# A change to a kernel

A Trainium2 kernel in raw Bass. Each change is traced through the code before it is run; then its result is given, and at the end why.

## The inputs

From the reference program:

~~~python
D_MODEL = 1024
BATCH = 1
SEQ = 512
DEPTH = 1
DEC_BATCH = 8
DEC_SEQ = 4
PAST_LEN = 4096
PAGE_SIZE = 128
RET_HEADS = 4
RET_DK = 128
RET_DV = 128
GLA_HEADS = 4
GLA_DK = 64
GLA_DV = 128
GLA_GATE_RANK = 16
GLA_GATE_TAU = 16.0
D_FF = 2816
CONV_WIDTH = 3
CHUNK = 64
ROPE_BASE = 10000.0
EPS = 1e-6
SPLIT_SIZES = (RET_HEADS * RET_DK, RET_HEADS * RET_DK, RET_HEADS * RET_DV, RET_HEADS * RET_DV,
               GLA_HEADS * GLA_DK, GLA_HEADS * GLA_DK, GLA_HEADS * GLA_DV, GLA_HEADS * GLA_DV,
               GLA_GATE_RANK, D_MODEL, D_MODEL)
D_IN = (2 * RET_HEADS * RET_DK + 2 * RET_HEADS * RET_DV + 2 * GLA_HEADS * GLA_DK
        + 2 * GLA_HEADS * GLA_DV + GLA_GATE_RANK + 2 * D_MODEL)
kernel_name = 'hybrid_retention_gla_convffn_step'
_drawn_inputs = setup_inputs
def setup_inputs(seed: int = 0) -> dict:
    key = jax.random.key(seed)
    ks = jax.random.split(key, 24)
    f32 = jnp.float32
    def nrm(k, shape, scale):
        return jax.random.normal(k, shape, f32) * scale
    def gain(k, shape):
        return 1.0 + 0.02 * jax.random.normal(k, shape, f32)
    return {
        'x_prompt': nrm(ks[0], (BATCH, SEQ, D_MODEL), 1.0),
        'x_sample': nrm(ks[1], (DEC_BATCH, DEC_SEQ, D_MODEL), 1.0),
        'state_ret': nrm(ks[2], (DEPTH, DEC_BATCH, RET_HEADS, RET_DK, RET_DV), 0.3),
        'state_gla': nrm(ks[3], (DEPTH, DEC_BATCH, GLA_HEADS, GLA_DK, GLA_DV), 0.3),
        'cache_conv': nrm(ks[4], (DEPTH, DEC_BATCH, CONV_WIDTH - 1, D_FF), 1.0),
        'ln1': gain(ks[5], (DEPTH, D_MODEL)),
        'w_in': nrm(ks[6], (DEPTH, D_MODEL, D_IN), D_MODEL ** -0.5),
        'w_gate_up': nrm(ks[7], (DEPTH, GLA_GATE_RANK, GLA_HEADS * GLA_DK), GLA_GATE_RANK ** -0.5),
        'b_gate_up': nrm(ks[8], (DEPTH, GLA_HEADS * GLA_DK), 0.1),
        'g_ret': gain(ks[9], (DEPTH, RET_HEADS * RET_DV)),
        'g_gla': gain(ks[10], (DEPTH, GLA_HEADS * GLA_DV)),
        'w_ret_out': nrm(ks[11], (DEPTH, RET_HEADS * RET_DV, D_MODEL), (RET_HEADS * RET_DV) ** -0.5),
        'w_gla_out': nrm(ks[12], (DEPTH, GLA_HEADS * GLA_DV, D_MODEL), (GLA_HEADS * GLA_DV) ** -0.5),
        'w_o': nrm(ks[13], (DEPTH, D_MODEL, D_MODEL), D_MODEL ** -0.5),
        'ln2': gain(ks[14], (DEPTH, D_MODEL)),
        'w_up': nrm(ks[15], (DEPTH, D_MODEL, 2 * D_FF), D_MODEL ** -0.5),
        'conv_w': nrm(ks[16], (DEPTH, CONV_WIDTH, D_FF), CONV_WIDTH ** -0.5),
        'conv_b': nrm(ks[17], (DEPTH, D_FF), 0.02),
        'w_down': nrm(ks[18], (DEPTH, D_FF, D_MODEL), D_FF ** -0.5),
        'ln_f': gain(ks[19], (D_MODEL,)),
    }
def setup_inputs(seed=0):
    import zlib
    import numpy as np
    out = dict(_drawn_inputs(seed))
    spreads = {}
    factors = {'g_ret': 8.0, 'g_gla': 8.0, 'ln2': 2.74, 'conv_b': 5.473, 'ln_f': 2.84}
    for name, (base, spread) in spreads.items():
        noise = np.random.default_rng([zlib.crc32(name.encode()), seed]).standard_normal(out[name].shape)
        drawn = base * np.exp(spread * noise) if base else spread * noise
        out[name] = __import__('jax').numpy.asarray(drawn.astype(out[name].dtype))
    for name, factor in factors.items():
        out[name] = (out[name] * factor).astype(out[name].dtype)
    return out
~~~

## The kernel

This version passes the check below. Parts that the changes do not touch are left out, as marked.

~~~python
from contextlib import ExitStack
import numpy as np
import concourse.bass as bass
from concourse import mybir
F32 = mybir.dt.float32
F32R = mybir.dt.float32r
U32 = mybir.dt.uint32
ALU = mybir.AluOpType
ACT = mybir.ActivationFunctionType
P = 128
D_MODEL, SEQ, DEC_BATCH, DEC_SEQ, PAST_LEN = 1024, 512, 8, 4, 4096
HEADS, RET_DK, DV, GLA_DK, RANK = 4, 128, 128, 64, 16
D_FF, CONV_WIDTH, CHUNK, EPS = 2816, 3, 64, 1e-6
NS = DEC_BATCH * DEC_SEQ
NT = SEQ + NS
HALF = NT // 2
NJ = SEQ // P
NC = SEQ // CHUNK
KD = D_MODEL // P
KF = D_FF // P
UC = 256
# ... lines 22 to 25 left out
HEAD_UNITS = [("gq", GQ), ("gk", GK), ("ga", GA), ("gv", GV), ("gv", GV + UC), ("rq", RQ), ("rq", RQ + UC),
              ("rk", RK), ("rk", RK + UC), ("rv", RV), ("rv", RV + UC), ("gg", GG), ("gg", GG + UC),
              ("rg", RG), ("rg", RG + UC)]
U_GATE = len(HEAD_UNITS)
# ... lines 30 to 36 stand in the diff
C2_DS, C2_QD, C2_TL, C2_TLS, C2_BM, C2_U, C2_U4, C2_N = 0, 128, 256, 272, 276, 284, 412, 444
def constants():
# ... lines 39 to 45 left out
    scale = RET_DK ** -0.5
# ... lines 47 to 70 left out
class Steps:
    def __init__(self, eng, sem):
        self.eng, self.sem, self.n, self.off = eng, sem, 0, 0
    def did(self, ins):
        ins.then_inc(self.sem, 1)
        self.n += 1
    def wait(self):
        self.eng.wait_ge(self.sem, self.off + self.n)
# ... lines 79 to 85 stand in the diff
    after = {
        (1, 0): [("vec",)], (1, 1): [("cache",)], (2, 1): [("sc",)], (3, 0): [("z",), ("zs",), ("la",)], (3, 1): [("v", 0)],
# ... lines 88 to 122 left out
def build(nc, A, O):
    USE = aux_uses()
# ... lines 125 to 127 left out
    T = NT * 4
    def at(name, shape, off, dt=F32):
        return nc.alloc_sbuf_tensor_at(name, shape, dt, offset=base + off)
    UB = KD * UC * 4
    raw = [at(f"raw{s}", [P, KD, UC], UB * s) for s in range(2)]
    whi = [at(f"whi{s}", [P, KD, UC], UB * (2 + s), F32R) for s in range(2)]
    wlo = [at(f"wlo{s}", [P, KD, UC], UB * (4 + s), F32R) for s in range(2)]
    o = 6 * UB
    resid = at("resid", [P, KD, NT], o)
# ... lines 137 to 145 stand in the diff
    o += (C1_N + NV) * 4
    rstd = at("rstd", [P, NT], o)
    rstd_col = at("rstd_col", [P, 8], o)
    R = o + T
# ... lines 150 to 204 left out
    pt = at("pt", [P, KF, 18], o)
# ... lines 206 to 217 left out
    rst = at("rst", [P, DV], vg_o + 6912)
    mhi = at("mhi", [P, KD, NT], R, F32R)
# ... lines 220 to 227 stand in the diff
    seqs = ext[:, 2 + SEQ:EXT].rearrange("p (b t) -> p b t", t=DEC_SEQ + 2)
    conv_seqs = cb[:, 2 + SEQ:EXT].rearrange("p (b t) -> p b t", t=DEC_SEQ + 2)[:, :, 0:DEC_SEQ]
# ... lines 230 to 236 stand in the diff
    ident = c1[:, C1_ID:C1_ID + P]
    ones = c1[:, C1_ONE:C1_ONE + P]
    eps = c1[:, C1_EPS:C1_EPS + 1]
    def vec(i):
        return vecs[:, i:i + 1]
    mm = ctx.enter_context(nc.psum_tensor("mm", [P, 4, 512], F32))
    ax = ctx.enter_context(nc.psum_tensor("ax", [P, 4, 512], F32))
    def slot(j):
        return mm[:, 2 * j:2 * j + 2, 0:HALF]
    def halves(t):
        return t.rearrange("p (a b) -> p a b", a=2)
    def bank(name, b):
        return ax[:, 2 * (USE[name] % 2) + b, :]
# ... lines 250 to 252 left out
    def sem(name):
        return ctx.enter_context(nc.semaphore(name))
    ln1_in = sem("ln1_in")
    c1_in, c2_in, vec_in, cache_in, rope_in, wg_in = map(sem, ("c1_in", "c2_in", "vec_in", "cache_in", "rope_in", "wg_in"))
    x_in = [sem(f"x_in{j}") for j in range(NJ + 1)]
    w0_in = [sem(f"w0_in{c}") for c in range(NJ)]
    landed = [sem(f"landed{s}") for s in range(2)]
    hi_ready, lo_ready = sem("hi_ready"), sem("lo_ready")
    hi0_part, lo0_part = sem("hi0_part"), sem("lo0_part")
    filled = [sem(f"filled{j}") for j in range(2)]
# ... lines 263 to 277 stand in the diff
    s0g_in, s0g_out, gst_out = map(sem, ("s0g_in", "s0g_out", "gst_out"))
# ... lines 279 to 286 left out
    rst_out = sem("rst_out")
# ... lines 288 to 301 stand in the diff
    FW = [n + 16 for n in F0]
    FU = [n + 4 for n in FW]
    FD = [n + KF for n in FU]
    def aux_wait_filled(eng, name):
        k = USE[name]
        eng.wait_ge(aux_filled[k % 2], k // 2 + 1)
    def aux_wait_drained(eng, name):
        k = USE[name]
        eng.wait_ge(aux_drained[k % 2], k // 2 + 1)
    def aux_take(eng, name):
        k = USE[name]
        if k >= 2:
            eng.wait_ge(aux_drained[k % 2], k // 2)
    def filled_sem(name):
        return aux_filled[USE[name] % 2]
    def drained_sem(name):
        return aux_drained[USE[name] % 2]
# ... lines 319 to 328 left out
        big, small = (vg, vgs) if h < HEADS else (vr, vrs)
# ... lines 330 to 332 left out
    def _(sp):
# ... lines 334 to 344 left out
        w_down = A["w_down"][0].rearrange("(k p) n -> p k n", p=P)
        w_ret = A["w_ret_out"][0].rearrange("(k p) n -> p k n", p=P)
        w_gla = A["w_gla_out"][0].rearrange("(k p) n -> p k n", p=P)
        def load(s, free, first, second, n1=4, n2=4):
            if free is not None:
                if not isinstance(free, int):
                    free = sp.snap(free)
                sp.wait_ge(lo_ready, free)
            sp.dma_start(raw[s][:, 0:n1, :], first).then_inc(landed[s], 16)
            sp.dma_start(raw[s][:, n1:n1 + n2, :], second).then_inc(landed[s], 16)
        def cols(w, c):
            return w[:, 0:4, bass.ds(c, UC)], w[:, 4:8, bass.ds(c, UC)]
        for u, (_, c) in enumerate(HEAD_UNITS[1:], 1):
# ... lines 358 to 369 left out
        with sp.Fori(1, 3) as it:
            for n in range(2):
                u = U_WO + n
                load(u % 2, it * 2 + (u - 3), *cols(w_o, it * 512 + (UC * n - 512)))
# ... lines 374 to 395 stand in the diff
        st = Steps(pool, pool_step)
        def spread(out, v3, v, h, ready, last_ready):
# ... lines 398 to 496 left out
        with pool.Fori(0, KF // 2) as i:
            for j in range(2):
# ... lines 499 to 502 left out
                pool.wait_ge(drained[j], i * 2 + FU[j] + 1)
                pool.wait_ge(ext_prev, t + 1)
                pool.tensor_copy(pt[:, bass.ds(t, 1), 0:2], ext[:, SEQ:SEQ + 2].unsqueeze(1)).then_inc(pool_step, 1)
                pool.tensor_copy(pt[:, bass.ds(t, 1), 2:18].rearrange("p o (b t) -> p o b t", t=2),
                                 seqs[:, :, DEC_SEQ:DEC_SEQ + 2].unsqueeze(1)).then_inc(ext_saved, 1)
# ... lines 508 to 513 stand in the diff
        pool.wait_ge(s0r_out[1], 32)
        pool.wait_ge(rst_out, 64)
    @block.scalar
    def _(act):
        st = Steps(act, act_step)
        def run(out, in_, func, done, **kw):
            return act.activation(out, in_, func, **kw).then_inc(done, 1)
        def hi(u, s, landed_count, slot_free=None):
            act.wait_ge(landed[s], landed_count - (32 if s == 0 else 0))
            if slot_free is not None:
                act.wait_ge(*slot_free)
            run(whi[s][:, :, :], raw[s][:, :, :], ACT.Copy, hi_ready)
# ... lines 526 to 528 left out
        def square(f, places):
            n = squares[0]
            if n > 1:
                act.wait_ge(acc_done, n - 1)
            run(places[n % 2][:, :], resid[:, f, :], ACT.Square, sq_done)
            squares[0] += 1
        squares = [0]
# ... lines 536 to 559 left out
                run(vecs[:, :], bank("vec", 0)[:, 0:NV], ACT.Copy, drained_sem("vec"))
# ... lines 561 to 691 left out
        with act.Fori(0, KF // 2) as i:
            for j in range(2):
# ... lines 694 to 696 left out
                if j == 1:
                    act.wait_ge(gelu_done, t)
                run(cb[:, 0:CONV], ext[:, 0:CONV], ACT.Identity, cb_first, scale=vecs[:, bass.ds(t + V_CW, 1)],
                    bias=vecs[:, bass.ds(t + V_CB, 1)])
                if j == 1:
# ... lines 702 to 781 stand in the diff
        act.dma_start(O[0][0].rearrange("(j p) d -> p j d", p=P)[:, j, :], y_nat[:, j, :]).then_inc(y_out_a, 16)
        act.wait_ge(y_out_a, 16)
    @block.vector
    def _(dve):
        st = Steps(dve, dve_step)
        def lo(u, s, count):
            dve.wait_ge(hi_ready, count)
            dve.tensor_tensor(wlo[s][:, :, :], raw[s][:, :, :], whi[s][:, :, :].bitcast(F32), ALU.subtract
                              ).then_inc(lo_ready, 1)
# ... lines 791 to 796 left out
        adds = [0]
        def add_square(out, places, first):
            n = adds[0]
            dve.wait_ge(sq_done, n + 1)
            if first:
                dve.tensor_copy(out[:, :], places[n % 2][:, :]).then_inc(acc_done, 1)
            else:
                dve.wait_ge(acc_done, n)
                dve.tensor_tensor(out[:, :], out[:, :], places[n % 2][:, :], ALU.add).then_inc(acc_done, 1)
            adds[0] += 1
# ... lines 807 to 1058 left out
        with dve.Fori(0, KF // 2) as i:
            st.off = i * 6
            for j in range(2):
# ... lines 1062 to 1077 left out
                dve.scalar_tensor_tensor(cb[:, 0:CONV], ext[:, 2:2 + CONV], vecs[:, bass.ds(t + (V_CW + 2 * KF), 1)],
                                         cb[:, 0:CONV], op0=ALU.mult, op1=ALU.add).then_inc(conv_done, 1)
            u = U_UP
            lo(u + 2, u % 2, i * 2 + (u + 3))
            for j in range(2):
# ... lines 1083 to 1119 stand in the diff
            if e == 0:
                ins.then_inc(last_rstd, 1)
            else:
# ... lines 1123 to 1141 stand in the diff
    def _(pe):
        def product(j, s, jj, ks, xh, xl, first=True, last=True, ready=None, banks=(0, 1)):
            for n, (kw, kx) in enumerate(ks):
# ... lines 1145 to 1147 left out
                wh, wl = whi[s][:, kw, c], wlo[s][:, kw, c]
                for m, (w, x) in enumerate(((wh, xh), (wh, xl), (wl, xh))):
                    for a in banks:
                        ins = pe.matmul(mm[:, 2 * j + a, 0:HALF], w, x[:, kx, HALF * a:HALF * (a + 1)],
# ... lines 1152 to 1154 left out
        def small(out, w, x, start=True, stop=True, done=None):
            ins = pe.matmul(out, w, x, start=start, stop=stop, skip_group_check=True)
            if done is not None:
                ins.then_inc(done, 1)
        def turn(out, in_, done=None):
            ins = pe.transpose(out, in_, ident[0:in_.shape[0], 0:in_.shape[0]])
            if done is not None:
                ins.then_inc(done, 1)
        def turn_tokens(name, src):
            aux_take(pe, name)
            for j in range(NJ):
                turn(bank(name, 0)[:, P * j:P * (j + 1)], src[:, P * j:P * (j + 1)])
            turn(bank(name, 1)[0:NS, 0:P], src[:, SEQ:NT], filled_sem(name))
# ... lines 1168 to 1220 left out
                turn(bank("vec", 0)[:, 0:NV], vrow[:, :], filled_sem("vec"))
# ... lines 1222 to 1391 left out
        def up(i, first=False):
# ... lines 1393 to 1397 left out
            for n in range(2):
                u = U_UP + n
                pe.wait_ge(lo_ready, i * 2 + (u + 1))
                for j in range(2):
                    pe.wait_ge(drained[j], i * 2 + (FU[j] + n))
                    product(j, u % 2, j, every, nhi, nlo, ready=ready if first and n == 0 and j == 0 else None
                            ).then_inc(filled[j], 1)
# ... lines 1405 to 1476 stand in the diff
OUTPUTS = [(1, SEQ, D_MODEL), (DEC_BATCH, DEC_SEQ, D_MODEL), (1, 1, HEADS, RET_DK, DV), (1, DEC_BATCH, HEADS, RET_DK, DV),
           (1, 1, HEADS, GLA_DK, DV), (1, DEC_BATCH, HEADS, GLA_DK, DV), (1, 1, CONV_WIDTH - 1, D_FF),
           (1, DEC_BATCH, CONV_WIDTH - 1, D_FF)]
# ... lines 1480 to 1492 left out
~~~

## The check

Each version is built for the chip and then run in the instruction-level simulator with its race detector on. The run must end, and the outputs must be finite and agree with the reference within bounds. A version can fail by a data race, a semaphore race, a deadlock, NaN or inf, wrong values, a read of memory that it has not written, or a refusal by the build. The simulator fills memory that was never written with NaN and refuses most reads of bytes that still belong to an earlier tile.

## Change 1, to the kernel above

~~~diff
--- before.py
+++ after.py
@@ -30,7 +30,9 @@
 U_WO = U_GATE + 12
 U_UP = U_WO + 4
 U_DOWN = U_UP + KF
-U_END = U_DOWN + 12
+KH = KF // 2
+MD = 4
+PARTS = 7 * MD
 V_LN1, V_LN2, V_LNF, V_GRET, V_GGLA, V_CW, V_CB = 0, 8, 16, 24, 28, 32, 32 + 3 * KF
 NV = V_CB + KF
 C1_ID, C1_ONE, C1_EPS, C1_N = 0, 128, 256, 264
@@ -79,7 +81,8 @@
 def aux_uses():
     names = ["ln1", ("x", NJ)] + [("x", j) for j in range(NJ)]
     names += [s[0] if len(s) == 1 and s[0] in ("rstd1", "vec", "cache") else s for s in middle_order() if s[0] in PSUM_STEPS]
-    names += ["rstd2"] + [("tail", i) for i in range(3)] + [("y", m) for m in range(KD - 2)] + [("ye", 0), ("ye", 1)]
+    names += ["rstd2"] + [("tail", i) for i in range(3)] + [("y", f) for f in range(MD)]
+    names += [("ya", 0), ("ya", 1)] + [("yb", f) for f in range(MD, KD)]
     return {n: k for k, n in enumerate(names)}
 PSUM_STEPS = ("rstd1", "vec", "cache", "v", "z", "zs", "b", "kt", "gs", "gt", "gu", "gx", "go", "gw", "gn", "rk", "rs0", "rs1", "ro", "rw", "rp", "rn")
 def middle_order():
@@ -137,9 +140,17 @@
     a0 = o + KD * T
     nhi = at("nhi", [P, KD, NT], a0, F32R)
     nlo = at("nlo", [P, KD, NT], a0 + KD * T, F32R)
-    y_nat = at("y_nat", [P, NJ, D_MODEL], a0)
-    y_smp = at("y_smp", [NS, D_MODEL], a0 + NJ * D_MODEL * 4)
-    tail_nat = at("tail_nat", [18, D_FF], a0 + (NJ + 1) * D_MODEL * 4)
+    y_nat = at("y_nat", [P, NJ, D_MODEL], 0)
+    AB = KH * P * 4
+    def part_of(t):
+        return t[:, :, :].rearrange("p k c -> p (k c)")[:, 0:KH * P].rearrange("p (k c) -> p k c", c=P)
+    chain = [part_of(raw[1]), part_of(raw[0])] + [at(f"chain{m}", [P, KH, P], a0 + (m - 2) * AB) for m in (2, 3)]
+    ring = [at(f"ring{i}", [P, KH, P], a0 + (2 + i) * AB) for i in range(3)]
+    dhi = [part_of(t) for t in whi]
+    dlo = [part_of(t) for t in wlo]
+    tail_nat = at("tail_nat", [P, 8 * P], a0 + 5 * AB)
+    y_smp = at("y_smp", [NS, D_MODEL], a0 + 5 * AB)
+    assert a0 + 5 * AB + D_MODEL * 4 + T <= a0 + 2 * KD * T
     o = a0 + 2 * KD * T
     c1 = at("c1", [P, C1_N], o)
     vecs = at("vecs", [P, NV], o + C1_N * 4)
@@ -220,8 +231,12 @@
     mlo = at("mlo", [P, KD, NT], R + KD * T, F32R)
     gsig = at("gsig", [P, 4, NT], vr_o)
     assert R + 2 * KD * T <= vr_o
-    ghi = at("ghi", [P, KF, NT], R, F32R)
-    glo = at("glo", [P, KF, NT], R + KF * T, F32R)
+    gact = at("gact", [P, KF, NT], R)
+    BB = KH * HALF * 4
+    bhi = [at(f"bhi{s}", [P, KH, HALF], R + KF * T + 2 * s * BB, F32R) for s in range(2)]
+    blo = [at(f"blo{s}", [P, KH, HALF], R + KF * T + (2 * s + 1) * BB, F32R) for s in range(2)]
+    first2 = at("first2", [P, KH, P], R + KF * T + 3 * BB)
+    finx = at("finx", [P, MD, 2 * P], R + KF * T + 2 * BB)
     f = R + 2 * KF * T
     ext = at("ext", [P, EXT], f)
     cb = at("cb", [P, EXT], f + 2272)
@@ -230,7 +245,7 @@
     gl = [at(f"gl{i}", [P, NT], f + 4544 + i * T) for i in range(2)]
     assert f + 4544 + 2 * T <= o
     facc = at("facc", [P, NT], f)
-    osq = [at("osq0", [P, NT], f + 3 * T), at("osq1", [P, NT], a0 + (NJ + 1) * D_MODEL * 4 + D_FF * 4)]
+    osq = [at("osq0", [P, NT], f + 3 * T), at("osq1", [P, NT], a0 + 5 * AB + D_MODEL * 4)]
     fin = [at(f"fin{i}", [P, NT], f + (1 + i) * T) for i in range(2)]
     ysil = [at(f"ysil{i}", [P, NT], C + i * T if i < HEADS else R + (8 + (2, 0, 3, 1)[i - HEADS]) * T)
             for i in range(2 * HEADS)]
@@ -263,15 +278,22 @@
     drained = [sem(f"drained{j}") for j in range(2)]
     aux_filled = [sem(f"aux_filled{j}") for j in range(2)]
     aux_drained = [sem(f"aux_drained{j}") for j in range(2)]
-    down_part = sem("down_part")
+    part_done, part_added = sem("part_done"), sem("part_added")
+    chain_in = [sem(f"chain_in{m}") for m in range(MD)]
+    chain_add = [sem(f"chain_add{m}") for m in range(MD)]
+    ring_in = [sem(f"ring_in{i}") for i in range(3)]
+    ring_add = [sem(f"ring_add{i}") for i in range(3)]
+    first2_in = sem("first2_in")
+    b_hi, b_lo, b_low, t_ready = map(sem, ("b_hi", "b_lo", "b_low", "t_ready"))
+    finx_ready = sem("finx_ready")
     act_step, dve_step, pool_step = sem("act_step"), sem("dve_step"), sem("pool_step")
     n_hi, n_lo = sem("n_hi"), sem("n_lo")
     x_kept = sem("x_kept")
     sq8_done, acc1_done = sem("sq8_done"), sem("acc1_done")
     sq_done, acc_done = sem("sq_done"), sem("acc_done")
     rstd_ready = sem("rstd_ready")
-    last_sq, last_fin, last_acc, last_sums, last_roots, last_rstd = map(
-        sem, ("last_sq", "last_fin", "last_acc", "last_sums", "last_roots", "last_rstd"))
+    last_sq, last_sums, last_roots, last_rstd = map(sem, ("last_sq", "last_sums", "last_roots", "last_rstd"))
+    finb_ready = sem("finb_ready")
     ones_row, masks_clear = sem("ones_row"), sem("masks_clear")
     z_abs, ln_done, la_ready = sem("z_abs"), sem("ln_done"), sem("la_ready")
     b_gap, decays, qkd_ready = sem("b_gap"), sem("decays"), sem("qkd_ready")
@@ -288,14 +310,38 @@
     silu_done, y_prod, y_hi, y_lo = map(sem, ("silu_done", "y_prod", "y_hi", "y_lo"))
     gate_done, m_sum, m_hi, m_lo = map(sem, ("gate_done", "m_sum", "m_hi", "m_lo"))
     ext_prev, ext_saved = sem("ext_prev"), sem("ext_saved")
-    cb_first, conv_done, gelu_done, gl_scaled, g_hi, g_lo = map(
-        sem, ("cb_first", "conv_done", "gelu_done", "gl_scaled", "g_hi", "g_lo"))
+    cb_first, conv_done, gelu_done, gl_scaled = map(sem, ("cb_first", "conv_done", "gelu_done", "gl_scaled"))
     fin_ready, conv_out, y_done, y_done_a, y_out, y_out_a = map(
         sem, ("fin_ready", "conv_out", "y_done", "y_done_a", "y_out", "y_out_a"))
     block = ctx.enter_context(nc.Block())
     HALVES = (slice(0, HALF), slice(HALF, NT))
     PAIR = (slice(0, GLA_DK), slice(GLA_DK, P))
-    LAST = (KD - 2, KD - 1)
+    LOWER, UPPER = slice(0, KH), slice(KH, KF)
+    PIECES = (slice(0, 4), slice(4, 8), slice(8, KH))
+    B_OF = ((LOWER, HALVES[1]), (LOWER, HALVES[1]), (LOWER, HALVES[0]), (LOWER, HALVES[1]),
+            (UPPER, HALVES[1]), (UPPER, HALVES[0]), (UPPER, HALVES[1]))
+    T_OF = {1: 0, 2: 3, 3: 6, 6: 9}
+    LOW = ((b_lo, KH), (b_lo, KH + 3), (b_lo, KH + 6), (b_low, 3), (b_low, 6), (b_lo, KH + 9), (b_lo, KH + 12))
+    SQUARES = ((16, 4, 0), (17, 5, 0), (18, 6, 0), (19, 7, 0), (20, 0, 1), (21, 1, 1), (21, 0, 0), (22, 2, 1), (22, 1, 0),
+               (23, 3, 1), (23, 2, 0), (24, 3, 0), (25, 4, 1), (25, 5, 1), (26, 6, 1))
+    def b_piece(p, i):
+        ks, t = B_OF[p]
+        return slice(ks.start + PIECES[i].start, ks.start + PIECES[i].stop), t
+    def ring_part(z):
+        return (4, 16, 24)[z // MD] + z % MD
+    def source(u):
+        p, m = divmod(u, MD)
+        if p in (1, 4, 6):
+            z = u - (4, 16, 24)[(1, 4, 6).index(p)] + MD * (1, 4, 6).index(p)
+            i, n = z % 3, 16 * (z // 3 + 1)
+            return ring[i], ((ring_add[i], n) if p == 1 else (ring_in[i], n))
+        if u == 2:
+            return first2, (first2_in, 16)
+        if p == 0:
+            return chain[m], (chain_in[m], 16)
+        return chain[m], (chain_add[m], 16 * (2, 3, 5).index(p) + 16)
+    def added(f, h):
+        return ((21 + f, 17 + f), (16, 21 + f))[f >= MD][h]
     def fills(j, u):
         return u + 1 if j == 1 or u < 2 else u
     F0 = [fills(j, U_GATE - 1) for j in range(2)]
@@ -374,22 +420,40 @@
         with sp.Fori(1, KF // 2 + 1) as it:
             load(U_UP % 2, it * 2 + (U_UP - 3), *cols(w_up, it * UC - UC))
             load((U_UP + 1) % 2, it * 2 + (U_UP - 2), *cols(w_up, it * UC + (D_FF - UC)))
-        with sp.Fori(1, 3) as it:
-            for n in range(6):
-                u, q, part = U_DOWN + n, n // 3, n % 3
-                c = bass.ds(it * 512 + (UC * q - 512), UC)
-                k0, n2 = 8 * part, 4 if part < 2 else 2
-                load(u % 2, it * 6 + (u - 7), w_down[:, k0:k0 + 4, c], w_down[:, k0 + 4:k0 + 4 + n2, c], 4, n2)
-        aux_wait_drained(sp, ("tail", 2))
-        sp.dma_start(O[6][0, 0], tail_nat[0:2, :]).then_inc(conv_out, 16)
-        sp.dma_start(O[7][0].rearrange("b r d -> (b r) d"), tail_nat[2:18, :]).then_inc(conv_out, 16)
+        def block(kh, mh, m):
+            return w_down[:, KH * kh:KH * (kh + 1), P * (MD * mh + m):P * (MD * mh + m + 1)]
+        for m in range(2):
+            w = block(0, 0, m)
+            sp.wait_ge(lo_ready, U_DOWN - 1 + m)
+            sp.dma_start(chain[m][:, 0:6, :], w[:, 0:6, :]).then_inc(landed[1 - m], 16)
+            sp.dma_start(chain[m][:, 6:KH, :], w[:, 6:KH, :]).then_inc(landed[1 - m], 16)
+        sp.dma_start(first2[:, :, :], block(0, 0, 2)).then_inc(first2_in, 16)
+        def ring_load(z):
+            if z >= 3:
+                sp.wait_ge(lo_ready, U_DOWN + ring_part(z - 3) + 1)
+            sp.dma_start(ring[z % 3][:, :, :], block(1, 0 if 4 <= z < 8 else 1, z % MD)).then_inc(ring_in[z % 3], 16)
+        for j in range(2):
+            sp.wait_ge(filled[j], FD[j])
+        sp.dma_start(chain[3][:, :, :], block(0, 0, 3)).then_inc(chain_in[3], 16)
+        ring_load(0)
+        sp.dma_start(chain[2][:, :, :], block(0, 0, 2)).then_inc(chain_in[2], 16)
+        ring_load(1)
+        ring_load(2)
+        for i in range(3):
+            aux_wait_drained(sp, ("tail", i))
+            c, r = slice(8 * P * i, min(8 * P * (i + 1), D_FF)), 32 * i
+            n = c.stop - c.start
+            sp.dma_start(O[6][0, 0][:, c], tail_nat[r:r + 2, 0:n]).then_inc(conv_out, 16)
+            sp.dma_start(O[7][0].rearrange("b r d -> (b r) d")[:, c], tail_nat[r + 2:r + 18, 0:n]).then_inc(conv_out, 16)
+        for z in range(3, 12):
+            ring_load(z)
         yp = O[0][0].rearrange("(j p) d -> p j d", p=P)
         for j in range(NJ - 1):
             sp.wait_ge(y_done, j + 1)
             sp.dma_start(yp[:, j, :], y_nat[:, j, :]).then_inc(y_out, 16)
         sp.wait_ge(y_done, NJ)
         sp.dma_start(O[1].rearrange("b t d -> (b t) d"), y_smp[:, :]).then_inc(y_out, 16)
-        sp.wait_ge(conv_out, 32)
+        sp.wait_ge(conv_out, 96)
         sp.wait_ge(y_out, 16 * NJ)
     @block.gpsimd
     def _(pool):
@@ -508,6 +572,68 @@
             for j in range(2):
                 pool.wait_ge(gelu_done, i * 2 + j + 1)
                 pool.tensor_tensor(gl[j][:, :], gl[j][:, :], rstd[:, :], ALU.mult).then_inc(gl_scaled, 1)
+        w_down = A["w_down"][0].rearrange("(k p) n -> p k n", p=P)
+        def add_block(dst, kh, mh, m, done):
+            pool.dma_start(dst[:, :, :], w_down[:, KH * kh:KH * (kh + 1), P * (MD * mh + m):P * (MD * mh + m + 1)],
+                           accum_op=ALU.add).then_inc(done, 16)
+        def chain_step(p, m):
+            if p == 0 and m == 2:
+                pool.wait_ge(chain_in[2], 16)
+            else:
+                pool.wait_ge(lo_ready, U_DOWN + MD * p + m + 1)
+            if p > 0:
+                pool.wait_ge(chain_add[m], 16 if p == 2 else 32)
+            add_block(chain[m], *{0: (0, 1), 2: (1, 1), 3: (1, 0)}[p], m, chain_add[m])
+        def ring_step(z):
+            pool.wait_ge(ring_in[z % 3], 16 * (z // 3 + 1))
+            add_block(ring[z % 3], 0, 1, z, ring_add[z % 3])
+        def combine(p, i, a, b, op):
+            n = T_OF[p] + i
+            if n > 0:
+                pool.wait_ge(t_ready, n)
+            c = PIECES[i]
+            a, b = (gact[:, ks.start + c.start:ks.start + c.stop, t] for ks, t in (a, b))
+            pool.tensor_tensor(gact[:, b_piece(p, i)[0], b_piece(p, i)[1]], a, b, op).then_inc(t_ready, 1)
+        def low_piece(p, i):
+            pool.wait_ge(b_hi, KH + 3 * (p - 1) + i + 1)
+            k, t = b_piece(p, i)
+            pool.tensor_tensor(blo[p % 2][:, PIECES[i], :], gact[:, k, t], bhi[p % 2][:, PIECES[i], :].bitcast(F32),
+                               ALU.subtract).then_inc(b_low, 1)
+            pool.wait_ge(b_low, 3 * (p - 3) + i + 1)
+        pool.wait_ge(b_lo, KH)
+        chain_step(0, 0)
+        for i in range(3):
+            combine(1, i, B_OF[2], B_OF[0], ALU.subtract)
+        chain_step(0, 1)
+        ring_step(0)
+        ring_step(1)
+        chain_step(0, 2)
+        ring_step(2)
+        for j in range(2):
+            pool.wait_ge(drained[j], FD[j])
+        combine(2, 0, B_OF[5], B_OF[2], ALU.subtract)
+        chain_step(0, 3)
+        combine(2, 1, B_OF[5], B_OF[2], ALU.subtract)
+        combine(2, 2, B_OF[5], B_OF[2], ALU.subtract)
+        ring_step(3)
+        for i in range(3):
+            pool.wait_ge(b_lo, KH + i + 1)
+            combine(3, i, B_OF[1], B_OF[5], ALU.subtract)
+        pool.wait_ge(t_ready, 9)
+        for p in (2, 3):
+            for i in range(3):
+                low_piece(p + 1, i)
+                chain_step(p, i)
+            chain_step(p, 3)
+        for i in range(3):
+            combine(6, i, B_OF[3], B_OF[4], ALU.add)
+        pool.wait_ge(t_ready, 12)
+        pool.wait_ge(part_done, 24)
+        for i in range(MD):
+            f = MD + i
+            pool.wait_ge(part_added, added(f, 0))
+            pool.tensor_scalar(finx[:, i, :], resid[:, f, 0:2 * P], vec(V_LNF + f), None, ALU.mult).then_inc(finx_ready, 1)
+            pool.wait_ge(finx_ready, i + 1)
         pool.wait_ge(gst_out, 32)
         pool.wait_ge(s0g_out, 32)
         pool.wait_ge(s0r_out[0], 32)
@@ -702,80 +828,104 @@
                     u = U_UP
                     hi(u + 2, u % 2, i * 32 + 32 * (u // 2 + 2), (filled[1], i * 2 + FU[1] + 1))
                 act.wait_ge(conv_done, t + 2)
+                act.wait_ge(drained[j], i * 2 + FU[j])
                 st.did(act.activation(gl[j][:, 0:SEQ], cb[:, 0:SEQ], ACT.Gelu))
                 run(gl[j][:, SEQ:NT].rearrange("p (b t) -> p b t", t=DEC_SEQ), conv_seqs, ACT.Gelu, gelu_done)
-            for j in range(2):
-                t = i * 2 + j
-                if j == 1:
-                    u = U_UP + 1
-                    hi(u + 2, u % 2, i * 32 + 32 * (u // 2 + 2), (filled[1], i * 2 + FU[1] + 2))
-                act.wait_ge(drained[j], i * 2 + FU[j] + 2)
-                run(ghi[:, bass.ds(t, 1), :].rearrange("p o t -> p (o t)"), gl[j][:, :], ACT.Copy, g_hi)
+            u = U_UP + 1
+            hi(u + 2, u % 2, i * 32 + 32 * (u // 2 + 2), (filled[1], i * 2 + FU[1] + 2))
+            act.wait_ge(drained[0], i * 2 + FU[0] + 2)
+            run(bhi[0][:, bass.ds(i, 1), :], gact[:, bass.ds(i, 1), HALVES[1]], ACT.Copy, b_hi)
         st.n += 2 * (KF // 2 - 1)
-        def tail_rows():
-            for i in range(3):
-                aux_wait_filled(act, ("tail", i))
-                t0, n = 8 * i, min(8, KF - 8 * i)
-                b = 2 * (USE[("tail", i)] % 2)
-                run(tail_nat[:, P * t0:P * (t0 + n)], ax[0:18, b:b + 2, :].rearrange("p a b -> p (a b)")[:, 0:P * n],
-                    ACT.Copy, drained_sem(("tail", i)))
-        def y_rows(*tiles):
-            for f in tiles:
-                aux_wait_filled(act, ("y", f))
-                st.did(act.activation(y_nat[:, :, P * f:P * (f + 1)], bank(("y", f), 0).rearrange("p (j c) -> p j c", j=NJ),
-                                      ACT.Copy))
-                run(y_smp[:, P * f:P * (f + 1)], bank(("y", f), 1)[0:NS, 0:P], ACT.Copy, drained_sem(("y", f)))
-        for q in range(4):
-            for part in range(3):
-                u = U_DOWN + 3 * q + part
-                if part == 2 and q < 3:
-                    for j in range(2):
-                        f = 2 * q + j
-                        act.wait_ge(drained[j], FD[j] + q + 1)
-                        if f >= 2:
-                            aux_wait_filled(act, ("y", f - 2))
-                        run(fin[j][:, :], resid[:, f, :], ACT.Copy, fin_ready, scale=vec(V_LNF + f))
-                        square(f, osq)
-                if (q, part) == (0, 0):
-                    tail_rows()
-                if u + 2 < U_END:
-                    after = ((down_part, 2 * q + 1), (down_part, 2 * q + 2), (filled[1], FD[1] + q + 1))[part]
-                    hi(u + 2, u % 2, 32 * (u // 2 + 2), after)
-                if part == 0 and q > 0:
-                    y_rows(2 * q - 2, 2 * q - 1)
-                if (q, part) == (3, 1):
-                    st.did(act.activation(rstd_col[:, NJ + 1:NJ + 2], eps, ACT.Sqrt))
-        def last_tile(e, j):
-            act.wait_ge(drained[j], FD[j] + 4 + e)
-            if e == 0:
-                act.wait_ge(acc_done, 2 * KD - 3 + j)
-                aux_wait_filled(act, ("y", KD - 4 + j))
-            t = HALVES[e]
-            run(osq[j][:, t], resid[:, LAST[j], t], ACT.Square, last_sq)
-            run(fin[j][:, t], resid[:, LAST[j], t], ACT.Copy, last_fin, scale=vec(V_LNF + LAST[j]))
-        def last_rows(e):
-            name, b = ("ye", e), mm[:, e, :]
-            act.wait_ge(last_sums, e + 1)
-            run(rstd_col[:, 2 * e:2 * e + 2], b[:, 2 * e:2 * e + 2], ACT.Sqrt, last_roots, scale=1.0 / D_MODEL, bias=eps)
-            if e == 1:
-                run(rstd_col[0:NS, NJ:NJ + 1], b[0:NS, NJ:NJ + 1], ACT.Sqrt, last_roots, scale=1.0 / D_MODEL,
-                    bias=eps[0:NS])
+        def tail_rows(i):
+            aux_wait_filled(act, ("tail", i))
+            n = min(8, KF - 8 * i)
+            b = 2 * (USE[("tail", i)] % 2)
+            run(tail_nat[32 * i:32 * i + 18, 0:P * n], ax[0:18, b:b + 2, :].rearrange("p a b -> p (a b)")[:, 0:P * n],
+                ACT.Copy, drained_sem(("tail", i)))
+        def high_part(u):
+            w, there = source(u)
+            act.wait_ge(*there)
+            act.wait_ge(part_done, u - 1)
+            run(dhi[(U_DOWN + u) % 2][:, :, :], w[:, :, :], ACT.Copy, hi_ready)
+        def high_piece(p, i):
+            if p in T_OF:
+                act.wait_ge(t_ready, T_OF[p] + i + 1)
+            if p >= 2:
+                act.wait_ge(part_done, MD * (p - 1))
+            k, t = b_piece(p, i)
+            run(bhi[p % 2][:, PIECES[i], :], gact[:, k, t], ACT.Copy, b_hi)
+        def square_half(f, h):
+            n = squares[0]
+            act.wait_ge(part_added, added(f, h))
+            act.wait_ge(acc_done, n - 1)
+            run(osq[n % 2][:, HALVES[h]], resid[:, f, HALVES[h]], ACT.Square, sq_done)
+            squares[0] += 1
+        def turned(name, rows, smp=None):
             aux_wait_filled(act, name)
-            out = y_nat[:, 2 * e:2 * e + 2, P * LAST[0]:].rearrange("p j (f c) -> p f j c", f=2)
-            ins = act.activation(out, bank(name, 0).rearrange("p (f j c) -> p f j c", f=2, j=2), ACT.Copy)
-            if e == 0:
-                ins.then_inc(drained_sem(name), 1)
+            if smp is None:
+                run(*rows, ACT.Copy, drained_sem(name))
             else:
-                st.did(ins)
-                run(y_smp[:, P * LAST[0]:], bank(name, 1)[0:NS, 0:2 * P], ACT.Copy, drained_sem(name))
-        last_tile(0, 0)
-        last_tile(0, 1)
-        last_tile(1, 0)
-        last_rows(0)
-        last_tile(1, 1)
-        last_rows(1)
+                st.did(act.activation(*rows, ACT.Copy))
+                run(*smp, ACT.Copy, drained_sem(name))
+        def y_rows(f):
+            c = slice(P * f, P * (f + 1))
+            j = 0 if f < MD else 2
+            name = ("y", f) if f < MD else ("yb", f)
+            turned(name, (y_nat[:, j:, c], bank(name, 0)[:, 0:P * (NJ - j)].rearrange("p (j c) -> p j c", c=P)),
+                   (y_smp[:, c], bank(name, 1)[0:NS, 0:P]))
+        for u in range(PARTS):
+            p, m = divmod(u, MD)
+            if u + 2 < PARTS:
+                high_part(u + 2)
+            if u < 3:
+                high_piece(1, u)
+            elif (u + 1) % MD < 3 and (u + 1) // MD + 1 < 7:
+                high_piece((u + 1) // MD + 1, (u + 1) % MD)
+            if u < 2:
+                for i in ((0, 1), (2,))[u]:
+                    tail_rows(i)
+            for step, f, h in SQUARES:
+                if step == u:
+                    square_half(f, h)
+            if 20 <= u < 24:
+                f = u - 20
+                act.wait_ge(part_added, added(f, 0))
+                if f >= 2:
+                    aux_wait_filled(act, ("y", f - 2))
+                run(fin[f % 2][:, :], resid[:, f, :], ACT.Copy, fin_ready, scale=vec(V_LNF + f))
+            if u == 21:
+                act.wait_ge(lo_ready, U_DOWN + 22)
+                act.wait_ge(conv_out, 96)
+            if 21 <= u < 25:
+                y_rows(u - 21)
+            if u == 24:
+                st.did(act.activation(rstd_col[:, NJ + 1:NJ + 2], eps, ACT.Sqrt))
+            if u == 25:
+                for f in (4, 5):
+                    aux_wait_filled(act, ("y", f - 2))
+                    run(fin[f % 2][:, 2 * P:NT], resid[:, f, 2 * P:NT], ACT.Copy, finb_ready, scale=vec(V_LNF + f))
+                for q in range(2):
+                    c = P * (MD + 2 * q)
+                    turned(("ya", q), (y_nat[:, 0:2, c:c + 2 * P].rearrange("p j (f c) -> p f j c", f=2),
+                                       bank(("ya", q), 0).rearrange("p (f j c) -> p f j c", f=2, j=2)))
+                act.wait_ge(last_sums, 1)
+                run(rstd_col[:, 0:2], mm[:, 0, 0:2], ACT.Sqrt, last_roots, scale=1.0 / D_MODEL, bias=eps)
+            if u == 26:
+                y_rows(4)
+                run(fin[0][:, 2 * P:NT], resid[:, 6, 2 * P:NT], ACT.Copy, finb_ready, scale=vec(V_LNF + 6))
+                y_rows(5)
+        act.wait_ge(part_added, PARTS)
+        act.wait_ge(acc_done, squares[0] - 1)
+        run(osq[squares[0] % 2][:, HALVES[1]], resid[:, 7, HALVES[1]], ACT.Square, last_sq)
+        run(fin[1][:, 2 * P:NT], resid[:, 7, 2 * P:NT], ACT.Copy, finb_ready, scale=vec(V_LNF + 7))
+        y_rows(6)
+        act.wait_ge(last_sums, 2)
+        run(rstd_col[:, 2:4], mm[:, 1, 2:4], ACT.Sqrt, last_roots, scale=1.0 / D_MODEL, bias=eps)
+        run(rstd_col[0:NS, NJ:NJ + 1], mm[0:NS, 1, NJ:NJ + 1], ACT.Sqrt, last_roots, scale=1.0 / D_MODEL, bias=eps[0:NS])
+        y_rows(7)
         act.wait_ge(last_rstd, 2)
-        aux_wait_drained(act, ("ye", 1))
+        aux_wait_drained(act, ("yb", 6))
+        aux_wait_drained(act, ("yb", 7))
         j = NJ - 1
         run(y_nat[:, j, :], y_nat[:, j, :], ACT.Copy, y_done_a, scale=rstd_col[:, j:j + 1])
         act.wait_ge(y_done_a, 1)
@@ -1083,37 +1233,60 @@
                 t = i * 2 + j
                 dve.wait_ge(gl_scaled, t + 1)
                 dve.wait_ge(filled[j], i * 2 + FU[j] + 2)
-                dve.tensor_tensor(halves(gl[j][:, :]), slot(j), halves(gl[j][:, :]), ALU.mult).then_inc(drained[j], 1)
-                if j == 1:
-                    u = U_UP + 1
-                    lo(u + 2, u % 2, i * 2 + (u + 3))
-                dve.wait_ge(drained[j], i * 2 + FU[j] + 2)
-                dve.wait_ge(g_hi, t + 1)
-                dve.tensor_tensor(glo[:, bass.ds(t, 1), :].rearrange("p o t -> p (o t)"), gl[j][:, :],
-                                  ghi[:, bass.ds(t, 1), :].rearrange("p o t -> p (o t)").bitcast(F32), ALU.subtract
-                                  ).then_inc(g_lo, 1)
+                dve.tensor_tensor(gact[:, bass.ds(t, 1), :].rearrange("p o (a b) -> p (o a) b", a=2), slot(j),
+                                  halves(gl[j][:, :]), ALU.mult).then_inc(drained[j], 1)
+                if j == 0:
+                    dve.wait_ge(drained[0], i * 2 + FU[0] + 2)
+                    dve.wait_ge(b_hi, i + 1)
+                    dve.tensor_tensor(blo[0][:, bass.ds(i, 1), :], gact[:, bass.ds(i, 1), HALVES[1]],
+                                      bhi[0][:, bass.ds(i, 1), :].bitcast(F32), ALU.subtract).then_inc(b_lo, 1)
+            u = U_UP + 1
+            lo(u + 2, u % 2, i * 2 + (u + 3))
         st.off, st.n = 0, st.n + 6 * (KF // 2 - 1)
-        for q in range(4):
-            for part in range(3):
-                u = U_DOWN + 3 * q + part
-                if part == 2 and q < 3:
-                    for j in range(2):
-                        f = 2 * q + j
-                        dve.wait_ge(filled[j], FD[j] + q + 1)
-                        dve.tensor_tensor(halves(resid[:, f, :]), slot(j), halves(resid[:, f, :]), ALU.add
-                                          ).then_inc(drained[j], 1)
-                        add_square(facc, osq, f == 0)
-                if u + 2 < U_END:
-                    lo(u + 2, u % 2, u + 3)
-        def last_tile(e, j):
-            t = HALVES[e]
-            dve.wait_ge(filled[j], FD[j] + 4 + e)
-            dve.tensor_tensor(resid[:, LAST[j], t], mm[:, 2 * j + e, 0:HALF], resid[:, LAST[j], t], ALU.add
-                              ).then_inc(drained[j], 1)
-        def last_squares(e):
-            dve.wait_ge(last_sq, 2 * e + 1)
-            dve.wait_ge(acc_done, 2 * KD - 2)
-            dve.tensor_tensor(facc[:, HALVES[e]], facc[:, HALVES[e]], osq[0][:, HALVES[e]], ALU.add).then_inc(last_acc, 1)
+        def add_part(u):
+            p, m = divmod(u, MD)
+            dve.wait_ge(part_done, u + 1)
+            if u > 0:
+                dve.wait_ge(part_added, u)
+            b = (mm, ax, ax, mm, ax, mm, mm)[p][:, m, 0:HALF]
+            r1, r2 = resid[:, m, :], resid[:, MD + m, :]
+            h0, h1 = HALVES
+            if p in (0, 4):
+                ins = dve.tensor_tensor(r1[:, h1], b, r1[:, h1], ALU.add)
+            elif p == 1:
+                st.did(dve.tensor_tensor(r1[:, h0], r1[:, h0], b, ALU.subtract))
+                ins = dve.tensor_tensor(r2[:, h0], b, r2[:, h0], ALU.add)
+            elif p in (2, 3):
+                if p == 3:
+                    st.did(dve.tensor_tensor(r1[:, h0], b, r1[:, h0], ALU.add))
+                ins = dve.tensor_tensor(halves(r2), halves(r2), b.unsqueeze(1).to_broadcast([P, 2, HALF]), ALU.subtract)
+            elif p == 5:
+                ins = dve.tensor_tensor(r1[:, h0], b, r1[:, h0], ALU.add)
+            else:
+                ins = dve.tensor_tensor(r2[:, h1], b, r2[:, h1], ALU.add)
+            ins.then_inc(part_added, 1)
+        def low_part(u):
+            w, _ = source(u)
+            s = (U_DOWN + u) % 2
+            dve.wait_ge(hi_ready, U_DOWN + u + 1)
+            dve.tensor_tensor(dlo[s][:, :, :], w[:, :, :], dhi[s][:, :, :].bitcast(F32), ALU.subtract).then_inc(lo_ready, 1)
+        def low_piece(p, i):
+            if p == 1:
+                dve.wait_ge(lo_ready, U_DOWN + 3)
+            dve.wait_ge(b_hi, KH + 3 * (p - 1) + i + 1)
+            k, t = b_piece(p, i)
+            dve.tensor_tensor(blo[p % 2][:, PIECES[i], :], gact[:, k, t], bhi[p % 2][:, PIECES[i], :].bitcast(F32),
+                              ALU.subtract).then_inc(b_lo, 1)
+        def add_half(h):
+            n = adds[0]
+            dve.wait_ge(sq_done, n + 1)
+            t = HALVES[h]
+            if n in (KD, KD + 4):
+                dve.tensor_copy(facc[:, t], osq[n % 2][:, t]).then_inc(acc_done, 1)
+            else:
+                dve.wait_ge(acc_done, n)
+                dve.tensor_tensor(facc[:, t], facc[:, t], osq[n % 2][:, t], ALU.add).then_inc(acc_done, 1)
+            adds[0] += 1
         def factors(e):
             dve.wait_ge(last_roots, 1 if e == 0 else 3)
             ins = dve.reciprocal(rstd_col[:, 2 * e:2 * e + 2], rstd_col[:, 2 * e:2 * e + 2])
@@ -1123,19 +1296,27 @@
                 st.did(ins)
                 dve.reciprocal(rstd_col[0:NS, NJ:NJ + 1], rstd_col[0:NS, NJ:NJ + 1]).then_inc(last_rstd, 1)
             dve.wait_ge(last_rstd, e + 1)
-            aux_wait_drained(dve, ("ye", e))
         def scale_rows(y, col):
             dve.tensor_scalar(y, y, col, None, ALU.mult).then_inc(y_done, 1)
-        last_tile(0, 0)
-        last_tile(0, 1)
-        last_squares(0)
-        last_tile(1, 0)
-        last_squares(1)
-        factors(0)
-        scale_rows(y_nat[:, 0, :], rstd_col[:, 0:1])
-        last_tile(1, 1)
-        scale_rows(y_nat[:, 1, :], rstd_col[:, 1:2])
+        for u in range(PARTS):
+            add_part(u)
+            if u + 2 < PARTS:
+                low_part(u + 2)
+            p, i = (1, u) if u < 3 else ((u + 1) // MD + 1, (u + 1) % MD)
+            if i < 3 and p in (1, 2, 5, 6):
+                low_piece(p, i)
+            for step, f, h in SQUARES:
+                if step == u:
+                    add_half(h)
+            if u == 26:
+                factors(0)
+                for q in range(2):
+                    aux_wait_drained(dve, ("ya", q))
+                for j in range(2):
+                    scale_rows(y_nat[:, j, :], rstd_col[:, j:j + 1])
         factors(1)
+        for f in (6, 7):
+            aux_wait_drained(dve, ("yb", f))
         scale_rows(y_nat[:, 2, :], rstd_col[:, 2:3])
         scale_rows(y_smp[:, :], rstd_col[0:NS, NJ:NJ + 1])
     @block.tensor
@@ -1405,72 +1586,85 @@
         up(0, first=True)
         with pe.Fori(1, KF // 2) as i:
             up(i)
-        def turn_out(*tiles):
-            for f in tiles:
-                pe.wait_ge(fin_ready, f + 1)
-                turn_tokens(("y", f), fin[f % 2])
-        for q in range(4):
-            for part in range(3):
-                u, k0 = U_DOWN + 3 * q + part, 8 * part
-                ks = [(k, k0 + k) for k in range(min(8, KF - k0))]
-                pe.wait_ge(lo_ready, u + 1)
-                if (q, part) == (3, 2):
-                    continue
-                for j in range(2):
-                    if part == 0:
-                        pe.wait_ge(drained[j], FD[j] + q)
-                    ready = (lambda kx: pe.wait_ge(g_lo, kx + 1)) if q == 0 and j == 0 else None
-                    ins = product(j, u % 2, j, ks, ghi, glo, first=part == 0, last=part == 2, ready=ready)
-                    if part == 2:
-                        ins.then_inc(filled[j], 1)
-                    elif j == 1:
-                        ins.then_inc(down_part, 1)
-                if part == 0 and q > 0:
-                    turn_out(2 * q - 2, 2 * q - 1)
-                if part == 0 and q == 0:
-                    pe.wait_ge(ext_saved, KF)
-                    for i in range(3):
-                        name = ("tail", i)
-                        aux_take(pe, name)
-                        for t in range(8 * i, min(8 * i + 8, KF)):
-                            m = t - 8 * i
-                            turn(bank(name, m // 4)[0:18, P * (m % 4):P * (m % 4 + 1)], pt[:, t, :],
-                                 filled_sem(name) if t == min(8 * i + 8, KF) - 1 else None)
-        def last_product(e, j):
-            product(j, (U_END - 1) % 2, j, [(k, 16 + k) for k in range(KF - 16)], ghi, glo, first=False, banks=(e,)
-                    ).then_inc(filled[j], 1)
-        def last_sum(e):
-            pe.wait_ge(drained[0], FD[0] + 4 + e)
-            pe.wait_ge(last_acc, e + 1)
-            for n, sq in enumerate((facc, osq[1])):
-                if n == 1:
-                    pe.wait_ge(last_sq, 2 * e + 2)
-                for j in (2 * e, 2 * e + 1):
-                    done = last_sums if e == 0 and n == 1 and j == 1 else None
-                    small(mm[:, e, j:j + 1], sq[:, P * j:P * (j + 1)], ones[:, 0:1], start=n == 0 and j == 2 * e,
-                          stop=n == 1, done=done)
-                if e == 1:
-                    small(mm[0:NS, e, NJ:NJ + 1], sq[:, SEQ:NT], ones[:, 0:1], start=False, stop=n == 1,
-                          done=last_sums if n == 1 else None)
-        def last_turn(e):
-            name = ("ye", e)
-            pe.wait_ge(last_fin, 2 * e + 2)
+        def part(u):
+            p, m = divmod(u, MD)
+            s = (U_DOWN + u) % 2
+            pe.wait_ge(lo_ready, U_DOWN + u + 1)
+            if m == 0:
+                pe.wait_ge(*LOW[p])
+            if p == 0:
+                pe.wait_ge(drained[m // 2], FD[m // 2])
+            elif p == 1:
+                for i in range(3):
+                    aux_wait_drained(pe, ("tail", i))
+            else:
+                pe.wait_ge(part_added, u + 1 - MD * (1, 3, 2, 2, 1)[p - 2])
+            b = (mm, ax, ax, mm, ax, mm, mm)[p][:, m, 0:HALF]
+            for k in range(KH):
+                wh, wl, xh, xl = dhi[s][:, k, :], dlo[s][:, k, :], bhi[p % 2][:, k, :], blo[p % 2][:, k, :]
+                for n, (w, x) in enumerate(((wh, xh), (wh, xl), (wl, xh))):
+                    ins = pe.matmul(b, w, x, start=k == 0 and n == 0 and p != 3, stop=k == KH - 1 and n == 2,
+                                    skip_group_check=True)
+            ins.then_inc(part_done, 1)
+        def turn_tail(i):
+            name = ("tail", i)
+            aux_take(pe, name)
+            for t in range(8 * i, min(8 * i + 8, KF)):
+                m = t - 8 * i
+                turn(bank(name, m // 4)[0:18, P * (m % 4):P * (m % 4 + 1)], pt[:, t, :],
+                     filled_sem(name) if t == min(8 * i + 8, KF) - 1 else None)
+        def turn_early(q):
+            name = ("ya", q)
+            pe.wait_ge(finx_ready, 2 * q + 2)
             aux_take(pe, name)
             for f in range(2):
                 for t in range(2):
-                    turn(bank(name, 0)[:, P * (2 * f + t):P * (2 * f + t + 1)], fin[f][:, P * (2 * e + t):P * (2 * e + t + 1)],
-                         filled_sem(name) if e == 0 and (f, t) == (1, 1) else None)
+                    turn(bank(name, 0)[:, P * (2 * f + t):P * (2 * f + t + 1)], finx[:, 2 * q + f, P * t:P * (t + 1)],
+                         filled_sem(name) if f and t else None)
+        def turn_late(f):
+            name = ("yb", f)
+            pe.wait_ge(finb_ready, f - MD + 1)
+            aux_take(pe, name)
+            for t in range(2):
+                turn(bank(name, 0)[:, P * t:P * (t + 1)], fin[f % 2][:, P * (2 + t):P * (3 + t)])
+            turn(bank(name, 1)[0:NS, 0:P], fin[f % 2][:, SEQ:NT], filled_sem(name))
+        def sums(e, sq, start, stop):
+            for j in (2 * e, 2 * e + 1):
+                small(mm[:, e, j:j + 1], sq[:, P * j:P * (j + 1)], ones[:, 0:1], start=start and j == 2 * e, stop=stop,
+                      done=last_sums if e == 0 and j == 1 else None)
             if e == 1:
-                for f in range(2):
-                    turn(bank(name, 1)[0:NS, P * f:P * (f + 1)], fin[f][:, SEQ:NT], filled_sem(name) if f else None)
-        last_product(0, 0)
-        last_product(0, 1)
-        last_product(1, 0)
-        last_sum(0)
-        last_turn(0)
-        last_product(1, 1)
-        last_sum(1)
-        last_turn(1)
+                small(mm[0:NS, e, NJ:NJ + 1], sq[:, SEQ:NT], ones[:, 0:1], start=False, stop=stop,
+                      done=last_sums if stop else None)
+        for u in range(PARTS):
+            part(u)
+            if u == 0:
+                pe.wait_ge(ext_saved, KF)
+                turn_tail(0)
+                turn_tail(1)
+            elif u == 1:
+                turn_tail(2)
+            elif 21 <= u < 25:
+                f = u - 21
+                pe.wait_ge(fin_ready, f + 1)
+                if f == 0:
+                    pe.wait_ge(part_added, 20)
+                turn_tokens(("y", f), fin[f % 2])
+            elif u == 25:
+                turn_early(0)
+                turn_early(1)
+                pe.wait_ge(acc_done, KD + 12)
+                pe.wait_ge(part_added, 25)
+                sums(0, facc, True, True)
+            elif u == 26:
+                turn_late(4)
+                turn_late(5)
+        turn_late(6)
+        pe.wait_ge(acc_done, KD + 15)
+        pe.wait_ge(part_added, 26)
+        sums(1, facc, True, False)
+        pe.wait_ge(last_sq, 1)
+        sums(1, osq[(KD + 15) % 2], False, True)
+        turn_late(7)
     ctx.close()
 INPUTS = ["x_prompt", "x_sample", "state_ret", "state_gla", "cache_conv", "ln1", "w_in", "w_gate_up", "b_gate_up",
           "g_ret", "g_gla", "w_ret_out", "w_gla_out", "w_o", "ln2", "w_up", "conv_w", "conv_b", "w_down", "ln_f"]
~~~

### Trace

1. The hunks in order.
- Constants: `U_END` goes, `KH=11`, `MD=4`, `PARTS=28` come.
- `aux_uses`: new order of y0..y3, ya0, ya1, yb4..yb7.
- Layout at `a0`: `chain`, `ring`, `tail_nat`/`y_smp`; `y_nat` moves over raw.
- Layout at `R`: `gact`, `bhi`, `blo`, `first2`, `finx`; `osq[1]` moves.
- Semaphores replaced; the tables `B_OF`, `T_OF`, `LOW`, `SQUARES` and `source` come.
- SP: block loads, six tail stores. Pool: accumulating DMAs, combinations, low pieces, `finx`.
- ACT and DVE: the up loop writes `gact` and the first B; then 28 parts. PE: 28 parts, turns and sums.

2. Layout. T=2176, BB=11·272·4=11968, and 4·BB=47872=22·T, so the B buffers end exactly at `f`. `first2` lies in `blo[1]` and `finx` (4096 B) in `bhi[1]`. AB=5632, 5·AB=28160, +4096+2176=34432, within 16T=34816. `y_nat` is 16384 B, exactly the two raws. `osq[0]` is f+6528..8704, inside the gl area.

3. Is the algebra right? Let a,b,c,d be weights (k low,m low), (k high,m low), (k low,m high), (k high,m high), and x,y,z,w the activations Lh0, Lh1, Uh0, Uh1. The chain holds a, then a+c, a+c+d, a+b+c+d; the ring gives c+d, b, d. The combinations give x−y, z−x, x−y−z, and w+x−y−z. Products: ay; (c+d)(x−y); (a+c)(z−x); bank 3 = ay+(a+c+d)(x−y−z), since p=3 uses start False on `mm`; bw; (a+b+c+d)z; d(w+x−y−z).
- r1h1 = ay+bw.
- r1h0 = −P1+bank3+P5 = ax+bz.
- r2h0 = P1−P2−bank3 = cx+dz.
- r2h1 = −P2−bank3+P6 = cy+dw.
All four match the signs in `add_part`.

4. Does p=3 accumulate onto the right bits? Part m of p=0 begins with start True in bank m, columns 0..271, and nothing starts another group in `mm` before p=3. The PSUM page says bits persist and a synchronised mid-group read is allowed; the wait `part_added >= u+1-12` gives that sync.

5. Up loop. U_DOWN=53, odd, so part 0 uses slot 1 and `chain[0]` in raw[1] agrees. SP waits `lo_ready` 52 and 53, which cover units 51 and 52. At i=10, `hi(53)` copies all 2048 columns; the tail of raw holds old written weights and is unused. ACT waits for `drained[0]` FU+2i+2 before `gact[i]`. For i=1 the row came from j=1 of trip 0: ACT's new wait `drained[j], i*2+FU[j]` before gelu covers it. The same wait protects `gl[j]` from DVE's last read now that ACT no longer reads it.

6. Can the loop lock? DVE at j=0 waits `b_hi` i+1, for which ACT first needs both gelus and `hi(u+2)` with `filled[1]` FU+2i+2. PE's n=1 products need the earlier drains, `drained[0]` and `drained[1]` at +1, and the lo of their own unit, all done before that wait. The load for that hi needs a lo of trip i−1. Moving the second lo to the end of the trip creates no cycle.

7. Pool overwrites. combine(1) replaces y after `b_lo` 11. combine(2) replaces x after t_ready 3, with z covered by both drains. combine(3) replaces x−y only after `b_lo` 11+i+1, after ACT's and DVE's reads of each piece. combine(6) replaces w after low_piece(4,i) ended by `b_low` 4..6. Its source x−y−z is still intact.

8. B slots. `high_piece` p≥2 waits part_done 4(p−1), the end of p−2, for the same parity. `b_hi` counts run 11+3(p−1)+i+1 in ACT's order: p=2 at u=3,4,5 and p=6 at u=19,20,21. `LOW` gives b_lo 11,14,17, b_low 3,6, b_lo 20,23, matching the split of DVE (1,2,5,6) and Pool (3,4). `blo[1]` versus `first2`: DVE waits `lo_ready` U_DOWN+3, the low of part 2.

9. Weights. `high_part(u)` waits part_done u−1, so part u−2 has freed dhi; the lo follows hi_ready. Ring z=3 loads after lo_ready for part 4 and is added after ring_in[0] 32; source(7) waits ring_add[0] 32. z=4 waits ring_in[1] 32. Only one load is in flight on each ring semaphore. `chain_add` 16, 32, 48 match p=2, 3, 5. Chain 2 is not used by part 2, so its add needs only chain_in[2].

10. Does Pool's order block? `low_piece(3,0)` needs ACT u=7, which needs high_part(9) from chain_add[1]=16, already issued. high_part(12) at ACT u=10 needs chain_step(2,0), behind low_piece(3,0) only. high_part(15) needs chain_step(2,3), whose lo_ready comes at DVE u=9, and b_hi for (3,2) comes at ACT u=9. The next round repeats this. SP reaches ring_load(3) after the tails, drained at ACT u=0 and u=1. None waits forward.

11. PSUM. p=1 waits all tails drained; p=2..6 wait the previous user of the same bank: u−4, u−12, u−8, u−8, u−4. Turn y0 waits part_added 20, freeing all ax banks. sums(0) in mm bank 0 waits 25; sums(1) in bank 1 waits 26. Within a bank, the first column starts and later columns find clear bits, so they overwrite.

12. Squares. Eight have been counted before. The table has 15 entries; index 4 is the first h1, matching copy at KD+4. Last h0 is index 11, so acc_done KD+12 suffices; all give KD+15, and the final square uses osq[1] after acc_done KD+14. `added` yields 21+f, 17+f, 16, 21+f, each at or after the last update of that half.

13. Ending. fin[0] for f=4 waits y2 filled, f=5 y3; f=6 follows y_rows(4), f=7 follows y_rows(5). finx starts after part_done 24, when p=5 has left `bhi[1]`. y_nat rows start after lo_ready U_DOWN+22, the last chain-0/1 read, and y_smp after conv_out 96. ya needs y2/y3 drained at ACT u=23, 24; PE reaches part 26 without ACT u=26. Counts y_done 4 and y_out 64 hold.

14. Legality. The DMA page allows accumulation only from GpSimd, as here, with equal dtypes. Pool touches no PSUM. Pool writes an F32R output in `low_piece`; the Trainium skill does not say whether the builder objects. Semaphore growth is net 18; the total is not visible. Users of `first2`'s bytes before the up phase are in omitted lines.

15. No fault found. The riskiest access is combine(3) over x−y, closed by `pool.wait_ge(b_lo, KH + i + 1)`. The remaining doubt is the unseen lifetimes and the F32R output on Pool. The forecast is a pass.

Verdict before the run: it passes the check (chance of passing: 80 in 100).

### Result

The version passed the check.

## Why change 1 passed

A near version read memory that it had not written, or went out of bounds:

~~~text
RuntimeError: Attempt to read data for sbuf tensor raw1_50 (id: 7) accessed memory that's potentially conflicting with
  - chain0_59 (line 133, 
~~~

From that version to this one:

~~~diff
--- before.py
+++ after.py
@@ -143,8 +143,10 @@
     y_nat = at("y_nat", [P, NJ, D_MODEL], 0)
     AB = KH * P * 4
-    chain = [at(f"chain{m}", [P, KH, P], (UB, 0, a0, a0 + AB)[m]) for m in range(MD)]
+    def part_of(t):
+        return t[:, :, :].rearrange("p k c -> p (k c)")[:, 0:KH * P].rearrange("p (k c) -> p k c", c=P)
+    chain = [part_of(raw[1]), part_of(raw[0])] + [at(f"chain{m}", [P, KH, P], a0 + (m - 2) * AB) for m in (2, 3)]
     ring = [at(f"ring{i}", [P, KH, P], a0 + (2 + i) * AB) for i in range(3)]
-    dhi = [at(f"dhi{s}", [P, KH, P], UB * (2 + s), F32R) for s in range(2)]
-    dlo = [at(f"dlo{s}", [P, KH, P], UB * (4 + s), F32R) for s in range(2)]
+    dhi = [part_of(t) for t in whi]
+    dlo = [part_of(t) for t in wlo]
     tail_nat = at("tail_nat", [P, 8 * P], a0 + 5 * AB)
     y_smp = at("y_smp", [NS, D_MODEL], a0 + 5 * AB)
~~~

The rule comes from the check and the message: in most reads, bytes read through one tensor must not still belong to another. The delicate place is the handover into `part(0)`. SP writes `chain[0]` while the up loop is still due to run its last trip. With `U_DOWN` = 53, that trip's `hi(u + 2, ...)` and `lo(u + 2, ...)` handle unit 53 and read all 2048 columns of `raw[1]`, of which SP has just replaced the first 1408.

In the near version `chain0` was its own tensor at offset `UB`, over the first 5632 of the 8192 bytes that `raw1` has in each partition. The loop's read then met bytes owned by another name, and the simulator refused. The reader is likely ACT's `hi`, because the message names `raw1_50` and `chain0_59` but not the instruction.

Here `chain = [part_of(raw[1]), part_of(raw[0])]` makes the load a write to `raw` itself. Columns 1408 to 2047 keep an earlier unit's weights, already written, and PE never uses their copies. `dhi` and `dlo` as views of `whi` and `wlo` do the same for what the loop writes and `part(0)` and `part(1)` read. `landed` orders the load before the read, as `lo_ready` orders the previous unit's read before the load. The algebra over seven products is also exact: `r1` gets ax+bz and ay+bw, `r2` gets cx+dz and cy+dw.

The trace in hindsight. The forecast was right. Step 5 came nearest to the decisive place: it placed `chain[0]` in raw[1] and saw that `hi(53)` "copies all 2048 columns" with a written tail. It did not say that this is allowed only because `chain[0]` is a view of `raw[1]`; step 2 checked byte ranges, not which tensor owns them. Step 15 named `combine(3)` as the riskiest access instead, which is soundly closed by `b_lo`. The pass settles, for this checker, the doubts of step 14: Pool's F32R output, the 18 extra semaphores and the unseen users of the bytes of `first2`. Those rested on left-out lines or unstated builder rules; no run on a chip is shown.

To carry over. When a change loads a buffer through a new name while an old loop still reads those bytes under the old name, check that the new name is a view of the old tensor and that any part the old read covers beyond the load was already written.
